# A change to a kernel

A Trainium2 kernel in raw Bass. Each change is traced through the code before it is run; then its result is given, and at the end why.

## The inputs

From the reference program:

~~~python
D_MODEL = 1024
BATCH = 1
SEQ = 256
DEPTH = 1
GRID_W = 64
CTX_LEN = 256
HEAD_DIM = 64
N_Q_HEADS = 8
N_KV_HEADS = 2
Q_PER_KV = N_Q_HEADS // N_KV_HEADS
ATTN_WIDTH = N_Q_HEADS * HEAD_DIM
KV_WIDTH = N_KV_HEADS * HEAD_DIM
WINDOW = 128
BLOCK = 128
ROPE_BASE = 10000.0
ROPE_PAIRS = HEAD_DIM // 4
CONV_WIDTH = D_MODEL // 2
CONV_K = 3
PEER_HEADS = 8
PEER_KEY_DIM = 256
PEER_N_KEYS = 128
PEER_N_EXPERTS = PEER_N_KEYS * PEER_N_KEYS
PEER_TOPK = 16
PEER_CHUNK = 128
N_MOD = 6
EPS = 1e-6
NEG_INF = -1e30
PROJ_SIZES = (ATTN_WIDTH, KV_WIDTH, KV_WIDTH, CONV_WIDTH, CONV_WIDTH, CONV_WIDTH, D_MODEL, D_MODEL)
PROJ_WIDTH = sum(PROJ_SIZES)
PROJ_SPLITS = tuple(int(s) for s in np.cumsum(PROJ_SIZES)[:-1])
KV_START = ATTN_WIDTH
KV_END = ATTN_WIDTH + 2 * KV_WIDTH
DEPTH_2 = 2
N_HEADS = 16
N_KV_HEADS_2 = 4
ROT_DIM = HEAD_DIM // 4
ROPE_THETA = 500000.0
MOBA_BLOCK = 256
MOBA_TOPK = 3
MOBA_QCHUNK = 32
D_FF = 2816
CONV_W = 3
N_A = DEPTH_2 // 2
N_B = DEPTH_2 - N_A
def setup_inputs(seed=0):
    out = dict(first_inputs(seed))
    for name, value in second_inputs(seed + 1).items():
        if name != "x":
            out[name + "_2"] = value
    return out
def setup_inputs(seed=0):
    import zlib
    import numpy as np
    out = dict(_drawn_inputs(seed))
    spreads = {}
    factors = {'attn_sink': 8.0,
     'attn_norm_2': 8.0,
     'kv_norm_2': 8.0,
     'sinks_b_2': 61.225,
     'ffn_norm_2': 4.712,
     'conv_b_2': 8.0,
     'final_norm_2': 8.316}
    for name, (base, spread) in spreads.items():
        noise = np.random.default_rng([zlib.crc32(name.encode()), seed]).standard_normal(out[name].shape)
        drawn = base * np.exp(spread * noise) if base else spread * noise
        out[name] = jnp.asarray(drawn.astype(out[name].dtype))
    for name, factor in factors.items():
        out[name] = (out[name] * factor).astype(out[name].dtype)
    return out
~~~

## The kernel

This version passes the check below. Parts that the changes do not touch are left out, as marked.

~~~python
from contextlib import ExitStack
import numpy as np
import concourse.bass as bass
from concourse import mybir
F32 = mybir.dt.float32
F32R = mybir.dt.float32r
U32 = mybir.dt.uint32
I32 = mybir.dt.int32
ALU = mybir.AluOpType
ACT = mybir.ActivationFunctionType
AX = mybir.AxisListType
P = 128
T = 256
TB = T // P
D = 1024
KT = D // P
# ... lines 17 to 42 left out
SLOTS = 3
CHUNK = 2048
WIDE = 256
# ... lines 46 to 84 left out
def shape_constants():
    c = np.zeros((P, C_END), np.float32)
    c[:, C_IDENT:C_IDENT + P] = np.eye(P)
    for m in range(P):
        d, base = m % HD, m - m % HD
        quarter, half = HD // 4, HD // 2
        first = (d % half) < quarter
# ... lines 92 to 118 left out
        self.eng, self.sem, self.n = eng, sem, 0
        self.before = 0
# ... lines 121 to 134 left out
def build(nc, a, out):
    ctx = ExitStack()
    with ctx:
        def sb(name, shape, dt=F32):
            return ctx.enter_context(nc.sbuf_tensor(name, shape, dt))
        def sem(name):
            return ctx.enter_context(nc.semaphore(name))
# ... lines 142 to 159 left out
        (wlow,) = over(("wlow", [P, SLOTS, CHUNK], F32R))
        wring = sb("wring", [P, SLOTS, CHUNK])
        head_sc, hits = over(("head_sc", [P, TB, PEER_HEADS, 2 * N_KEYS], F32), ("hits", [P, 2, TOPK, TOPK], F32))
        whigh = sb("whigh", [P, SLOTS, CHUNK], F32R)
        g_high, g_low = over(("g_high", [P, FF_TILES, T], F32R), ("g_low", [P, FF_TILES, T], F32R))
        _, c_high, c_low = over(("before_c", [P, 40 * T], F32), ("c_high", [P, KT, T], F32R),
                                ("c_low", [P, KT, T], F32R))
        _, f_high, f_low = over(("before_f", [P, 44 * T], F32), ("f_high", [P, KT, T], F32R),
# ... lines 168 to 172 left out
        a_high, a_low = over(("a_high", [P, KT, T], F32R), ("a_low", [P, KT, T], F32R))
# ... lines 174 to 205 left out
        banks = ctx.enter_context(nc.psum_tensor("banks", [P, 8, 512], F32))
# ... lines 207 to 218 left out
        v2 = arena[:, 2 * KT * T:3 * KT * T].rearrange("p (b n) -> p b n", b=TB)
# ... lines 220 to 228 left out
        mod_sum = spare[:, 0:len(MODS_DVE) * 2 * WIDE].rearrange("p (n s w) -> p n s w", n=len(MODS_DVE), s=2)
# ... lines 230 to 238 left out
        peer_acc = hT[:, :, :].rearrange("p (b k) t -> p b (k t)", b=TB)
# ... lines 240 to 264 left out
        w_rounded, w_split = sem("w_rounded"), sem("w_split")
# ... lines 266 to 286 left out
        dot_ready, gelu_ready, share_ready = sem("dot_ready"), sem("gelu_ready"), sem("share_ready")
        coef_ready, diag_ready = sem("coef_ready"), sem("diag_ready")
        acc_ready, acc_turned, acc_read = sem("acc_ready"), sem("acc_turned"), sem("acc_read")
# ... lines 290 to 296 stand in the diff
        silu_ready, ff_ready = sem("silu_ready"), sem("ff_ready")
        down_made, fall_made = sem("down_made"), sem("fall_made")
        final_rows_in, x_rows_made = sem("final_rows_in"), sem("x_rows_made")
# ... lines 300 to 304 left out
        def mask(first, blocks):
            return const[:, C_MASK + first * P:C_MASK + (first + blocks) * P]
# ... lines 307 to 310 left out
        FIRST_SLOT = 10
        def attention_plan(which):
            heads, each = ((HEADS_1, 2), (HEADS_2, 4), (HEADS_2, 4))[which]
# ... lines 314 to 322 stand in the diff
                                 half=half, last=first + each == 8 * half + 8)
                        group_count[0] += 1
                        g["mask"] = (mask(4 * qb, 4), mask(1 - qb, 1 + qb), mask(9 - qb, 1 + qb))[which]
                        g["bank"] = 6 + qb
                        g["sink0"] = (8 * half, None, 8 + 8 * half)[which]
                        plan["groups"].append(g)
            if which == 0:
                plan.update(q=q1, k=lambda h: kdup1[:, h // 4, :], v=v1, vcol=lambda h: (h // 4) * HD, o=o1)
            elif which == 1:
# ... lines 332 to 334 left out
            groups = plan["groups"]
            def number_quads(g):
                g["quads"] = []
                for _ in range(len(g["heads"]) * g["blocks"] // 4):
                    g["quads"].append((quad_count[0], quad_count[1]))
                    quad_count[0] += 1
                    quad_count[1] += 1
            def number_finish(g):
# ... lines 343 to 349 stand in the diff
                if slot - BACK in plan["at"] and plan["at"][slot - BACK]["last"]:
                    number_finish(plan["at"][slot - BACK])
                if slot - TURN in plan["at"]:
                    number_quads(plan["at"][slot - TURN])
            return plan
        plans = [attention_plan(n) for n in range(3)]
        every_group = [g for plan in plans for g in plan["groups"]]
# ... lines 357 to 360 left out
        def sinks_before(g):
            return sum(f["last"] and f["sink0"] is not None for f in every_group[:g["n"]])
        def exps_before(g):
            return sum(len(f["heads"]) for f in every_group[:g["n"]])
        def norm_bank(norm):
            return banks[:, (4, 5, 4, 6, 7, 6, 6, 6)[norm], 0:T]
        def normed(norm, tiles=KT):
            return norm * KT // 2 + (tiles + 1) // 2
# ... lines 369 to 375 stand in the diff
        fills = [0] * SLOTS
        splits = 0
        def add(src, used, kts=KT, split=True):
            nonlocal splits
            slot = len_of_ring[0] % SLOTS
            len_of_ring[0] += 1
            c = dict(src=src, used=used, slot=slot, kts=kts, landed=16 * (fills[slot] + 1))
            fills[slot] += 1
            if split:
                c["split"] = splits
                splits += 1
            chunks.append(c)
            return c
# ... lines 389 to 391 left out
        for i in in_order:
            in_chunks.append(add(chunk_of(a["w_in"], W_IN_CHUNKS[i]), (proj_made, i) if i else (kv_made, 2)))
        in_chunks[0:2] = in_chunks[1], in_chunks[0]
        out_chunks = [add(chunk_of(w, i), (mix_made, 4 * b + 2 * i + 2), kts=4)
                      for b, w in enumerate((a["w_attn_out"], a["w_conv_out"])) for i in range(2)]
        mix_chunks = [add(chunk_of(a["w_mix_out"], i), (mix_made, 9 + i)) for i in range(4)]
        pq_chunks = [add(chunk_of(a["peer_w_q"], i), (pq_made, i + 1), split=False) for i in range(8)]
        proj2_chunks, wo_chunks, ffn_plan = [], [], []
        for l in range(LAYERS):
            if l == 0:
                srcs = [chunk_of(a["w_qkv_a_2"], i) for i in range(12)]
            else:
                srcs = ([chunk_of(a["w_kv_b_2"], 0)] + [chunk_of(a["w_q_b_2"], i) for i in range(3)] +
# ... lines 405 to 412 stand in the diff
            value = add(chunk_of(a["w_up_2"], up0 + FF_STEPS), (value_made, l * FF_STEPS + 1))
            slots = [gate["slot"], value["slot"], len_of_ring[0] % SLOTS]
            ffn_plan.append(dict(slots=slots, fills=[fills[slots[0]] - 1, fills[slots[1]] - 1, fills[slots[2]]],
                                 split=first))
# ... lines 417 to 421 left out
        to_split = [c for c in chunks if "split" in c]
        def half_views(slot, kts, tensor):
            v = tensor[:, slot, :].rearrange("p (k n) -> p k n", k=kts)
            if kts == 2:
                return [v[:, j, :] for j in range(2)]
            n = CHUNK // kts // 2
            return [v[:, :, j * n:(j + 1) * n] for j in range(2)]
        def ffn_split(l, kind, i, last=False):
            base = 2 * ffn_plan[l]["split"]
# ... lines 431 to 435 left out
        def _(sp):
            held = [None] * SLOTS
            def load(slot, src, used):
                if held[slot] is not None:
# ... lines 440 to 442 left out
            def load_mod(i):
                sp.dma_start(mod_early[i].rearrange("p k n -> p (k n)"), chunk_of(a["w_mod"], i)).then_inc(mod_in[i], 16)
# ... lines 445 to 457 left out
            for l in range(LAYERS + 1):
                while at < len(chunks):
                    c = chunks[at]
                    if c is in_chunks[5]:
                        sp.wait_ge(h_ready, normed(1))
                        sp.dma_start(cT[:, :, :].rearrange("p k t -> p (k t)"), a["peer_sub_keys"]).then_inc(keys_in, 16)
                    if c is proj2_chunks[0][0]:
# ... lines 465 to 467 left out
                    if l < LAYERS and c["used"][0] is value_made:
# ... lines 469 to 472 left out
                def ffn_up(i):
                    for s, made in ((0, gate_made), (1, value_made)):
                        cols = a["w_up_2"][bass.ds(i * P + (2 * l + s) * FF_STEPS * P, P), :]
                        load(slots[s], cols, (made, i + (f0 + 1)))
                def ffn_down(i, slot=slots[2]):
                    rows = a["w_down_2"][bass.ds(i * P + l * FF_STEPS * P, P), :]
# ... lines 479 to 489 left out
            for b in range(TB):
                sp.wait_ge(out_half, 2 * (b + 1))
                sp.dma_start(out[0, b * P:(b + 1) * P, :], tok_a[:, b, :]).then_inc(out_stored, 16)
            sp.wait_ge(out_stored, 16 * TB)
        @block.tensor
        def _(pe):
            high_low = ((a_high, a_low), (c_high, c_low), (f_high, f_low))
            def passes(dst, w, x, k, first, last, w_moves=False):
                (wh, wl), (xh, xl) = w, x
                for n, (l, r) in enumerate(((wh, xh), (wh, xl), (wl, xh))):
# ... lines 500 to 503 left out
            def tile_pair(bank, c, operand, coming=None, only=(0, 1), columns=0):
                for j in only:
                    if columns % 2 == 0:
                        half = j if c["kts"] == KT else columns // 2
                        if j == 0 or c["kts"] == KT:
                            pe.wait_ge(w_split, 2 * c["split"] + half + 1)
# ... lines 510 to 529 left out
            def token_major(dst, c, operand, tb, lo, width):
                for k in range(KT):
                    mm = passes(dst, tuple((lambda k, t=t: t[:, c["slot"], :].rearrange("p (k n) -> p k n", k=KT)
                                            [:, k, lo:lo + width]) for t in (whigh, wlow)),
# ... lines 534 to 547 left out
            def scale_columns(which):
                pe.wait_ge(scale_ready, which + 1)
                for b in range(TB):
# ... lines 551 to 560 left out
            def mod_chunk(p):
                pe.wait_ge(mod_in[MODS_PE[p]], 16)
                for k in range(KT):
                    mm = nc.tensor.matmul(banks[0:2, p % 2, WIDE:2 * WIDE], csil[:, k, :], mod_early[MODS_PE[p]][:, k, :],
# ... lines 565 to 570 left out
            def mod_columns(n):
                pe.wait_ge(mod_added, n + 1)
                for j in range(2):
                    t = 2 * MODS_DVE[n] + j
                    for which in range(2):
                        mm = nc.tensor.matmul(banks[:, 7, 2 * t + which:2 * t + which + 1],
                                              mod_sum[:, n, which, j * P:(j + 1) * P], ones[:, 0:1], start=True,
# ... lines 578 to 589 left out
            def key_value(j, half):
                c = in_chunks[0]
                wh, wl = (t[:, c["slot"], :].rearrange("p (k n) -> p k n", k=KT)[:, :, half * P:(half + 1) * P]
                          for t in (whigh, wlow))
                pe.wait_ge(w_split, 2 * c["split"] + half + 1)
# ... lines 595 to 602 left out
            def score(plan, g):
# ... lines 604 to 606 left out
                if plan["which"] > 0:
                    pe.wait_ge(roped2, (None, 5, 10)[plan["which"]] + g["first"] // 4)
                width = g["blocks"] * P
                each = len(g["heads"]) // 2
                for j, h in enumerate(g["heads"]):
                    base = (h % 2) * HD
                    at = (j % each) * width
                    mm = nc.tensor.matmul(banks[:, 2 + j // each, at:at + width],
                                          plan["q"][base:base + HD, h // 2, g["qb"] * P:(g["qb"] + 1) * P],
                                          plan["k"](h)[base:base + HD, 0:width], start=True, stop=True)
                mm.then_inc(score_made, 1)
            def bank_of(quad):
                if quad >= 2:
# ... lines 620 to 625 stand in the diff
                        at = 4 * n + b
                        if at % g["blocks"] == 0:
                            pe.wait_ge(exp_ready, exps_before(g) + at // g["blocks"] + 1)
# ... lines 629 to 631 left out
            def weigh(plan, g):
                blocks = g["blocks"]
                if g["first"] % 8 == 0 and g["finish_before"] is not None:
# ... lines 635 to 640 stand in the diff
                        at = 4 * n + b
                        h = g["heads"][at // blocks]
                        kb = at % blocks
# ... lines 644 to 648 left out
            def turn_heads(g):
                pe.wait_ge(o_scaled, g["finish"] + 1)
                bank = bank_of(g["finish_quad"])
                for t in range(4):
                    mm = nc.tensor.transpose(banks[:, bank, t * P:(t + 1) * P], tmp[:, g["qb"], t * P:(t + 1) * P],
                                             ident)
                mm.then_inc(quad_turned, 1)
            def attention_slot(plan, slot):
# ... lines 657 to 659 left out
                if slot - WEIGH in at:
                    weigh(plan, at[slot - WEIGH])
                if slot - TURN in at:
# ... lines 663 to 680 stand in the diff
                if slot == 2:
                    for which in range(2):
                        key_value(which, 0)
                        key_value(which, 1)
                if i < 16:
                    if j == 0 and i >= 2:
                        pe.wait_ge(proj_read, i - 1)
                    mm = tile_pair(i % 2, in_chunks[i + 1], high_low[0], (h_ready, 0) if slot == 0 else None, only=(j,))
# ... lines 689 to 708 left out
                if slot == FIRST_SLOT:
# ... lines 710 to 715 left out
            for n, c in enumerate(out_chunks):
# ... lines 717 to 727 left out
            for i, c in enumerate(mix_chunks):
# ... lines 729 to 733 left out
            def key_scores(h):
# ... lines 735 to 737 left out
                for b in range(TB):
# ... lines 739 to 766 left out
            def turn_back(b):
# ... lines 768 to 770 left out
                for g in range(2):
                    for j in range(4):
# ... lines 773 to 775 left out
                        else:
                            nc.tensor.matmul(banks[:, g, j * P:(j + 1) * P], part, ident, start=(j == 0), stop=False,
                                             skip_group_check=True)
                    if b == 0:
                        mm.then_inc(acc_turned, 1)
            def row_by_features(n):
                for g in range(2):
                    for j in range(4):
                        at = D + (4 * g + j) * P
                        mm = nc.tensor.matmul(banks[:, g, j * P:(j + 1) * P], ring[n % RING][:, at:at + P],
                                              diag[:, n % DIAGS, :], start=False, stop=(n == ROWS - 1),
                                              skip_group_check=True)
# ... lines 788 to 815 left out
            for l in range(LAYERS):
                pending = []
                def rotate():
# ... lines 819 to 823 left out
                    if r >= 2:
                        pe.wait_ge(roped2, r - 1)
# ... lines 826 to 830 left out
                def project(n, j):
# ... lines 832 to 836 left out
                    if l == 1:
                        norm = {("k", 0): 4, ("q", 0): 5}.get((kind, c))
# ... lines 839 to 841 left out
                    if kind == "v":
                        if j == 0:
                            pe.wait_ge(w_split, 2 * chunk["split"] + 2)
                            if c == 0:
                                scale_columns(l)
                        mm = token_major(banks[:, m % 2, j * WIDE:(j + 1) * WIDE], chunk, operand, j, 0, WIDE)
                    else:
                        mm = tile_pair(m % 2, chunk, operand,
                                       (h_ready, normed(norm, 0)) if norm and j == 0 else None, only=(j,))
# ... lines 851 to 853 left out
                    if norm is not None and norm != 5:
# ... lines 855 to 858 left out
                    if kind != "v":
                        pending.append(m)
                    m += 1
                plan, chunks2 = plans[1 + l], len(proj2[l])
                for slot in range(plan["slots"]):
                    n, j = divmod(slot, 2)
                    if n < chunks2:
# ... lines 866 to 877 stand in the diff
                    if 0 <= early < 3:
                        pe.wait_ge(o_ready, 4 + 4 * l)
# ... lines 880 to 891 stand in the diff
                        if not (first and l == 0):
                            pe.wait_ge(taken, i + f0)
                        for j in range(2):
                            pe.wait_ge(w_split, ffn_split(l, ("gate", "value")[s], i) + (j + 1))
                            wh, wl = (t[:, slots[s], :].rearrange("p (k n) -> p k n", k=KT)[:, :, j * P:(j + 1) * P]
                                      for t in (whigh, wlow))
                            for k in range(KT):
                                if first and s == 0 and j == 0 and k % 2 == 0:
# ... lines 900 to 905 left out
                        if first and s == 0:
                            norm_sum()
                def down_pair(i, kk, last):
                    pe.wait_ge(w_split, ffn_split(l, "down", i, last) + (kk + 1))
                    weights = (t[:, slots[0 if last else 2], :].rearrange("p (k n) -> p k n", k=2)[:, kk, :]
                               for t in (whigh, wlow))
                    return tuple(weights), tuple(t[:, bass.ds(i * 2 + kk, 1), :].rearrange("p a t -> p (a t)")
                                                 for t in (g_high, g_low))
                def ffn_down(i, first=False, last=False):
                    pe.wait_ge(ff_ready, i + (f0 + 1))
                    for kk in range(2):
                        (wh, wl), (gh, gl) = down_pair(i, kk, last)
                        for t in range(KT):
                            for n, (w, g) in enumerate(((wh, gh), (wh, gl), (wl, gh))):
                                mm = nc.tensor.matmul(banks[:, t // 2, (t % 2) * T:(t % 2 + 1) * T],
                                                      w[:, t * P:(t + 1) * P], g,
                                                      start=(first and t % 2 == 0 and kk == 0 and n == 0),
                                                      stop=(last and kk == 1 and n == 2), skip_group_check=True)
                    mm.then_inc(down_made, 1)
                def ffn_down_banks(i):
                    pe.wait_ge(ff_ready, i + (f0 + 1))
                    halves = [down_pair(i, kk, True) for kk in range(2)]
                    for t in range(KT):
                        for kk, ((wh, wl), (gh, gl)) in enumerate(halves):
                            for n, (w, g) in enumerate(((wh, gh), (wh, gl), (wl, gh))):
                                mm = nc.tensor.matmul(banks[:, t // 2, (t % 2) * T:(t % 2 + 1) * T],
                                                      w[:, t * P:(t + 1) * P], g, start=False,
                                                      stop=(kk == 1 and n == 2), skip_group_check=True)
                        if t % 2:
                            mm.then_inc(fall_made if t < KT - 1 else down_made, 1)
                def x_by_rows():
                    for b in range(TB):
                        for k in range(KT):
                            nc.tensor.matmul(banks[:, 2 * b + k // 4, (k % 4) * P:(k % 4 + 1) * P],
                                             xT[:, k, b * P:(b + 1) * P], ident, start=(k % 4 == 0), stop=False,
                                             skip_group_check=True)
                def down_rows(i, b, kk, last):
                    (wh, wl), (gh, gl) = down_pair(i, kk, last)
                    for g, w in ((gh, wh), (gh, wl), (gl, wh)):
                        for half in range(2):
                            mm = nc.tensor.matmul(banks[:, 2 * b + half, :], g[:, b * P:(b + 1) * P],
                                                  w[:, half * 512:(half + 1) * 512], start=False,
                                                  stop=(last and kk == 1), skip_group_check=True)
                    return mm
                def ffn_down_rows(i, last=False):
                    pe.wait_ge(ff_ready, i + (f0 + 1))
                    if last:
                        for b in range(TB):
                            for kk in range(2):
                                mm = down_rows(i, b, kk, last)
                            mm.then_inc(x_rows_made, 1)
                        return
                    for kk in range(2):
                        for b in range(TB):
                            mm = down_rows(i, b, kk, last)
# ... lines 961 to 977 left out
        def _(act):
# ... lines 979 to 987 left out
            def round_weights(slot, kts, landed_value, only=(0, 1)):
# ... lines 989 to 991 left out
                for j in only:
                    copy(half_views(slot, kts, whigh)[j], half_views(slot, kts, wring)[j]).then_inc(w_rounded, 1)
# ... lines 994 to 1021 left out
            def columns_out(which):
                act.wait_ge(rcol_made, which + 1)
                copy(rcol, banks[:, 7, 0:TB]).then_inc(rcol_read, 1)
            def rows_out(i):
# ... lines 1026 to 1028 left out
                copy(mod_row[:, i % 2, :], banks[0:2, i % 2, WIDE:2 * WIDE]).then_inc(mod_row_read, 1)
# ... lines 1030 to 1045 left out
            def shift(dst, count, group, which, high=None):
                for k in range(KT):
# ... lines 1048 to 1050 left out
                    ins.then_inc(shifted_x if high is not None else shifted, 1)
# ... lines 1052 to 1142 left out
            for g in range(4):
                if g < 2:
                    round_next()
                if g >= 2:
                    for j in (2 * g - 4, 2 * g - 3):
                        act.wait_ge(merge_made, j + 1)
                        pair = slice(2 * j, 2 * j + 2)
                        copy(a_high[:, pair, :], merged[:, pair, :]).then_inc(merge_rounded, 1)
# ... lines 1151 to 1154 left out
            def scores_out(h):
                act.wait_ge(ps_made, h + 1)
                copy(head_sc[:, :, h, :], banks[:, 4 + h % 2, :].rearrange("p (b n) -> p b n", b=TB)).then_inc(ps_read, 1)
# ... lines 1158 to 1212 left out
            for l in range(LAYERS):
                if l == 0:
                    act.wait_ge(gain_ready, 1)
                    round_gained(4, gain2, a_high)
# ... lines 1217 to 1229 left out
                else:
                    query = next(split_next)
                    round_gained(12, vcol[:, V_KVN:V_KVN + KT], f_high, range(3))
                    round_weights(query["slot"], KT, query["landed"], only=(0,))
                    round_gained(12, vcol[:, V_KVN:V_KVN + KT], f_high, (3,))
                    round_weights(query["slot"], KT, query["landed"], only=(1,))
                    square(xT, x_part, 12)
                    round_gained(12, vcol[:, V_ATTN + KT:V_ATTN + 2 * KT], a_high)
                    sqrt(6)
                    round_next()
                def projected(n):
# ... lines 1241 to 1246 left out
                    if kind == "v":
                        for b in range(TB):
                            ins = nc.scalar.activation(v2[:, b, c * WIDE:(c + 1) * WIDE],
                                                       banks[:, m % 2, b * WIDE:(b + 1) * WIDE], ACT.Copy,
                                                       scale=rcol[:, b:b + 1])
                        ins.then_inc(proj2_read, 1)
                    else:
                        if r >= 2:
                            act.wait_ge(roped2, r - 1)
# ... lines 1256 to 1258 left out
                plan, chunks2 = plans[1 + l], len(proj2[l])
                for slot in range(plan["slots"]):
# ... lines 1261 to 1267 stand in the diff
                    if j == 1 and n < chunks2:
                        round_next()
                for _ in range(2):
# ... lines 1271 to 1274 left out
                round_weights(value["slot"], KT, value["landed"], only=(0,))
                round_gained(*to_ffn, (3,))
                round_weights(value["slot"], KT, value["landed"], only=(1,))
# ... lines 1278 to 1282 left out
                def begin(i, s, first):
                    taken, begun = ((gate_taken, gate_begun), (value_taken, value_begun))[s]
                    if not first:
# ... lines 1286 to 1294 left out
                def ffn(i, first=False, last=False):
                    begin(i, 0, first)
# ... lines 1297 to 1300 left out
                    begin(i, 1, first)
# ... lines 1302 to 1310 left out
                ffn(0, first=(l == 0))
# ... lines 1312 to 1316 left out
            for b in range(TB):
# ... lines 1318 to 1334 left out
        def _(pool):
            for n, tile in enumerate(DOT_TILES):
# ... lines 1337 to 1354 left out
            pool.wait_ge(wo_made, 4 * LAYERS)
            pool.dma_start(final_rows, a["final_rows"]).then_inc(final_rows_in, 16)
        @block.vector
        def _(dve):
# ... lines 1359 to 1362 left out
            def angles():
# ... lines 1364 to 1377 left out
                V.tensor_scalar(tmp[:, 0, T:2 * T], turns, -1.0, float(np.pi / 2), ALU.mult, ALU.add).then_inc(angles_ready, 1)
            split_next = iter(to_split)
            def low_weights(slot, kts, count, only=(0, 1)):
                for j, (w, high, low) in enumerate(zip(*(half_views(slot, kts, t) for t in (wring, whigh, wlow)))):
# ... lines 1382 to 1384 left out
                    V.tensor_tensor(low, w, high.bitcast(F32), ALU.subtract).then_inc(w_split, 1)
            def low_next():
                c = next(split_next, None)
                if c is not None:
                    low_weights(c["slot"], c["kts"], 2 * c["split"])
# ... lines 1390 to 1472 left out
            def rope_key():
# ... lines 1474 to 1477 left out
                V.tensor_tensor(kraw[:, 0:T], kraw[:, 0:T], tmp[:, 0, 0:T], ALU.add).then_inc(roped, 1)
            def rope_query(g):
# ... lines 1480 to 1486 left out
                V.tensor_tensor(pair, pair, t, ALU.add).then_inc(roped, 1)
# ... lines 1488 to 1508 left out
            def maxima(g):
                n, heads, width = g["n"], len(g["heads"]), g["blocks"] * P
                lo, each = g["first"] % 8, len(g["heads"]) // 2
# ... lines 1512 to 1534 left out
                    V.tensor_tensor(sinkexp[:, g["half"], g["qb"], :], lowered[:, g["half"], g["qb"], :],
                                    sinks[:, g["sink0"]:g["sink0"] + 8], ALU.subtract).then_inc(sink_shifted, 1)
            def normalise(g):
                half, qb = g["half"], g["qb"]
                dve.wait_ge(exp_ready, exps_before(g) + len(g["heads"]))
# ... lines 1540 to 1547 left out
                V.tensor_tensor(tmp[:, qb, :].rearrange("p (h d) -> p h d", h=8),
                                banks[:, g["bank"], :].rearrange("p (h d) -> p h d", h=8),
                                inverse[:, qb, :].unsqueeze(2).to_broadcast([P, 8, HD]), ALU.mult).then_inc(o_scaled, 1)
# ... lines 1551 to 1602 left out
            for g in range(8):
# ... lines 1604 to 1611 left out
                else:
# ... lines 1613 to 1615 left out
                    V.tensor_tensor(flat(merged[:, sl, :]), flat(merged[:, sl, :]), tmp[:, g % 2, :],
                                    ALU.add).then_inc(merge_made, 1)
                    if g > 4:
                        for j in (g - 5, g - 4)[:1 + (g == 7)]:
                            pair = slice(2 * j, 2 * j + 2)
                            dve.wait_ge(merge_rounded, j + 1)
                            low_pair(flat(a_low[:, pair, :]), flat(merged[:, pair, :]),
                                     flat(a_high[:, pair, :])).then_inc(merge_ready, 1)
# ... lines 1624 to 1745 left out
            def turned_in(b):
# ... lines 1747 to 1756 left out
                if b < TB - 1:
# ... lines 1758 to 1780 left out
            low_next()
            turned_in(1)
            dve.wait_ge(gain_ready, 1)
            low_gained(2, gain2, a_high, a_low)
            low_next()
            def table_scale(which):
                step.mark(V.tensor_tensor(turn[:, 0, :], cos2[:, :], rstd[:, which, :], ALU.mult))
                step.link(V.tensor_tensor(turn[:, 1, :], sin2[:, :], rstd[:, which, :], ALU.mult))
            def both_norms():
# ... lines 1790 to 1793 left out
                low_next()
# ... lines 1795 to 1807 left out
            for l in range(LAYERS):
# ... lines 1809 to 1811 left out
                else:
                    low_gained(5, vcol[:, V_ATTN + KT:V_ATTN + 2 * KT], a_high, a_low)
                    low_next()
# ... lines 1815 to 1817 left out
                def rope_chunk(n):
# ... lines 1819 to 1830 left out
                    V.tensor_tensor(dst, dst, t, ALU.add).then_inc(roped2, 1)
                    r += 1
                plan, chunks2 = plans[1 + l], len(proj2[l])
                for slot in range(plan["slots"]):
# ... lines 1835 to 1839 left out
                    attention_slot(plan, slot)
                    if j == 1 and n < chunks2:
                        low_next()
# ... lines 1843 to 1848 stand in the diff
                    dve.wait_ge(wo_made, 4 * l + g + 1)
# ... lines 1850 to 1862 stand in the diff
                norm_inverse(5 + 2 * l)
                over_tiles = rstd[:, 1, :].unsqueeze(1).to_broadcast([P, 2, T])
                f0, slots = l * FF_STEPS, ffn_plan[l]["slots"]
# ... lines 1866 to 1871 left out
                def taps(i, s, count):
                    begun, done = ((gate_begun, gate_done), (value_begun, value_done))[s]
                    dve.wait_ge(begun, i + (f0 + 1))
                    for back in (1, 2):
                        tap0 = V_CONVW + (l * CONV_W + 2 - back) * 2 * FF_TILES + s * FF_TILES
                        for j in range(2):
                            ins = V.scalar_tensor_tensor(
                                out=cbuf[:, s, j, back:T], in0=ubuf[:, s, j, 0:T - back],
                                scalar=vcol[:, bass.ds(i * 2 + (tap0 + j), 1)], in1=cbuf[:, s, j, back:T],
                                op0=ALU.mult, op1=ALU.add)
# ... lines 1882 to 1886 left out
                def ffn(i, last=False):
# ... lines 1888 to 1902 left out
                    if last:
                        low_weights(slots[0], 2, ffn_split(l, "down", i, last), only=(0,))
# ... lines 1905 to 1907 left out
                    low_weights(slots[0 if last else 2], 2, ffn_split(l, "down", i, last), only=(1,) if last else (0, 1))
# ... lines 1909 to 1913 left out
                low_next()
                if l == LAYERS - 1:
                    break
                for g in range(4):
                    dve.wait_ge(*((fall_made, g + 1) if g < 3 else (down_made, FF_STEPS)))
                    ins = V.tensor_tensor(flat(xT[:, 2 * g:2 * g + 2, :]), banks[:, g, :],
                                          flat(xT[:, 2 * g:2 * g + 2, :]), ALU.add)
# ... lines 1921 to 1926 left out
                low_next()
            dve.wait_ge(final_rows_in, 16)
            for b in range(TB):
                dve.wait_ge(x_rows_made, b + 1)
                for half in (1, 0):
                    if half == 0:
                        dve.wait_ge(rows_squared, 2 * b + 1)
                    cols = slice(half * 512, (half + 1) * 512)
# ... lines 1935 to 1942 left out
def vectors(v):
    order = [v["c"][0], v["c_ctx"], v["b_mod"][0], v["norm1_g"][0], v["norm2_g"][0], v["final_g"], v["conv_w"][0],
             v["kv_norm_2"], v["final_norm_2"], None, v["attn_norm_2"], v["ffn_norm_2"], v["conv_b_2"], None,
             v["conv_w_2"]]
    rows, at = [], 0
    for part, end in zip(order, [8, V_BMOD, V_N1, V_N2, V_FINAL1, V_CONV1, V_KVN, V_FINAL2, V_FINAL2 + KT, V_ATTN, V_FFN,
                                 V_CONVB, V_CONVB + LAYERS * 2 * FF_TILES, V_CONVW, V_END]):
        rows.append(np.zeros((end - at, P), np.float32) if part is None else part.reshape(end - at, P))
        at = end
    sinks = np.concatenate([v["attn_sink"][0], v["sinks_b_2"][0]])
    return np.ascontiguousarray(np.concatenate([np.concatenate(rows).T, np.tile(sinks, (P, 1))], axis=1))
def feature_major(x):
    return np.ascontiguousarray(x.reshape(T, KT, P).transpose(2, 1, 0)).reshape(P, KT * T)
# ... lines 1956 to 1962 stand in the diff
def row_chunks(w):
    w = w.reshape(-1, 2, P, D)
    return np.ascontiguousarray(w.transpose(0, 2, 1, 3)).reshape(-1, CHUNK)
def kernel(**inputs):
# ... lines 1967 to 1969 left out
    arrays = {name: np.ascontiguousarray(inputs[name]) for name in NAMES}
    arrays["w_mod_t"] = np.ascontiguousarray(inputs["w_mod"][0][:, 2 * D:].T)
    arrays["c_rows"] = np.ascontiguousarray(np.tile(inputs["c"], (P, 1)))
    arrays["final_rows"] = np.ascontiguousarray(np.tile(inputs["final_norm_2"].reshape(1, D), (P, 1)))
    arrays["const"] = shape_constants()
    arrays["vectors"] = vectors(inputs)
    arrays["x"], arrays["ctx"] = feature_major(inputs["x"][0]), feature_major(inputs["ctx"][0])
    arrays["peer_sub_keys"] = np.ascontiguousarray(
        inputs["peer_sub_keys"][0].reshape(2 * PEER_HEADS, N_KEYS, P).transpose(2, 0, 1)).reshape(P, 2 * PEER_HEADS * N_KEYS)
# ... lines 1979 to 1985 stand in the diff
        feed[f"in_{name}"] = v
        aps[name] = nc.dram_tensor(f"in_{name}", v.shape, mybir.dt.from_np(v.dtype), kind="ExternalInput").ap()
# ... lines 1988 to 1991 left out
~~~

## The check

Each version is built for the chip and then run in the instruction-level simulator with its race detector on. The run must end, and the outputs must be finite and agree with the reference within bounds. A version can fail by a data race, a semaphore race, a deadlock, NaN or inf, wrong values, a read of memory that it has not written, or a refusal by the build. The simulator fills memory that was never written with NaN and refuses most reads of bytes that still belong to an earlier tile.

## Change 1, to the kernel above

~~~diff
--- before.py
+++ after.py
@@ -290,7 +290,7 @@
         proj2_made, proj2_read = sem("proj2_made"), sem("proj2_read")
         rot2_made, roped2 = sem("rot2_made"), sem("roped2")
         dup2_made, dup2_read = sem("dup2_made"), sem("dup2_read")
-        wo_made, wo_read = sem("wo_made"), sem("wo_read")
+        wo_made, wo_used = sem("wo_made"), sem("wo_used")
         gate_made, value_made = sem("gate_made"), sem("value_made")
         gate_begun, value_begun = sem("gate_begun"), sem("value_begun")
         gate_done, value_done = sem("gate_done"), sem("value_done")
@@ -314,9 +314,13 @@
             plan = dict(groups=[], which=which, high=a_high, low=a_low)
             if which == 0:
                 plan.update(high=o_high, low=o_low)
-            for half in range(heads // 8):
-                for qb in range(TB):
-                    for first in range(8 * half, 8 * half + 8, each):
+            order = [(half, qb, first) for half in range(heads // 8) for qb in range(TB)
+                     for first in range(8 * half, 8 * half + 8, each)]
+            if which > 0:
+                order = [(first // 8, qb, first) for first in range(0, heads, each) for qb in range(TB)]
+            for half, qb, first in order:
+                if True:
+                    if True:
                         blocks = 4 if which == 0 else qb + 1
                         heads_in = list(range(first, first + each, 2)) + list(range(first + 1, first + each, 2))
                         g = dict(n=group_count[0], first=first, heads=heads_in, qb=qb, blocks=blocks,
@@ -343,7 +347,7 @@
                 g["finish"], g["finish_quad"] = finish_count[0], quad_count[0]
                 finish_count[0] += 1
                 quad_count[0] += 1
-            plan["first"], apart = ((FIRST_SLOT, 2), (16, 1), (9, 1))[which]
+            plan["first"], apart = ((FIRST_SLOT, 2), (14, 1), (7, 1))[which]
             plan["at"] = {plan["first"] + apart * n: g for n, g in enumerate(groups)}
             plan["slots"] = max(plan["at"]) + BACK + 2
             for slot in range(plan["slots"]):
@@ -369,7 +373,7 @@
         proj2 = [[("q", n) for n in range(4)] + [("k", n) for n in range(4)] + [("v", n) for n in range(4)],
                  [("k", 0)] + [("q", n) for n in range(3)] + [("v", 0), ("q", 3)]]
         def rot_bank(r):
-            return 0 if r == 12 else 4 + r % 2
+            return {7: 6, 11: 6, 12: 0}.get(r, 4 + r % 2)
         def chunk_of(w, n):
             return w[n * P:(n + 1) * P, :]
         chunks = []
@@ -405,8 +409,8 @@
                         [chunk_of(a["w_kv_b_2"], 1), chunk_of(a["w_q_b_2"], 3)])
             done = sum(len(c) for c in proj2_chunks)
             proj2_chunks.append([add(src, (proj2_made, done + i + 1)) for i, src in enumerate(srcs)])
-            wo_chunks.append([add(chunk_of((a["w_o_a_2"], a["w_o_b_2"])[l], i), (wo_made, 4 * l + i + 1))
-                              for i in range(4)])
+            wo_chunks.append([add(chunk_of((a["w_o_a_2"], a["w_o_b_2"])[l], i),
+                                  (wo_used, 3 * l + i + 1) if i < 3 else (wo_made, 4 * l + 4), kts=2) for i in range(4)])
             first = splits
             up0 = l * 2 * FF_STEPS
             gate = add(chunk_of(a["w_up_2"], up0), (gate_made, l * FF_STEPS + 1))
@@ -620,6 +624,8 @@
                     pe.wait_ge(quad_copied, quad - 1)
                 return 4 + quad % 2
             def turn_probs(g):
+                if g is plans[1]["groups"][0] or g is plans[2]["groups"][0]:
+                    pe.wait_ge(roped2, 7 if g is plans[1]["groups"][0] else 11)
                 for n, (quad, _e) in enumerate(g["quads"]):
                     bank = bank_of(quad)
                     for b in range(4):
@@ -635,6 +641,7 @@
                     pe.wait_ge(o_scaled, g["finish_before"] + 1)
                 if plan["which"] > 0:
                     pe.wait_ge(proj2_read, (None, 9 + g["first"] // 4, 17)[plan["which"]])
+                    pe.wait_ge(roped2, (None, 8, 12)[plan["which"]])
                 for n, (quad, e) in enumerate(g["quads"]):
                     pe.wait_ge(quad_copied, quad + 1)
                     for b in range(4):
@@ -663,18 +670,32 @@
                     turn_probs(at[slot - TURN])
                 if slot in at:
                     score(plan, at[slot])
-            def wo_part(l, g, half):
-                c = wo_chunks[l][g]
-                for j in range(2):
-                    pe.wait_ge(w_split, 2 * c["split"] + j + 1)
-                    for k in range(4 * half, 4 * half + 4):
-                        for n, (w, x) in enumerate(((whigh, a_high), (whigh, a_low), (wlow, a_high))):
-                            mm = nc.tensor.matmul(
-                                banks[:, g, j * T:(j + 1) * T],
-                                w[:, c["slot"], :].rearrange("p (k n) -> p k n", k=KT)[:, k, j * P:(j + 1) * P],
-                                x[:, k, :], start=(half == 0 and j == 0 and k == 0 and n == 0),
-                                stop=(k == KT - 1 and n == 2), skip_group_check=True)
-                return mm
+            def wo_rows(l, i, only=(0, 1)):
+                c = wo_chunks[l][i]
+                halves = []
+                for kk in only:
+                    pe.wait_ge(w_split, 2 * c["split"] + kk + 1)
+                    halves.append([t[:, c["slot"], :].rearrange("p (k n) -> p k n", k=2)[:, kk, :]
+                                   for t in (whigh, wlow)])
+                def product(t, kk, w):
+                    at, k = slice(t * P, (t + 1) * P), 2 * i + kk
+                    for n, (w, x) in enumerate(((w[0], a_high), (w[0], a_low), (w[1], a_high))):
+                        mm = nc.tensor.matmul(banks[:, t // 2, (t % 2) * T:(t % 2 + 1) * T], w[:, at], x[:, k, :],
+                                              start=(k == 0 and t % 2 == 0 and n == 0), stop=(k == KT - 1 and n == 2),
+                                              skip_group_check=True)
+                    return mm
+                if i == 3:
+                    for t in range(KT):
+                        for kk, w in zip(only, halves):
+                            mm = product(t, kk, w)
+                        if t % 2:
+                            mm.then_inc(wo_made, 1)
+                    return
+                for kk, w in zip(only, halves):
+                    for t in range(KT):
+                        mm = product(t, kk, w)
+                if only[-1] == 1:
+                    mm.then_inc(wo_used, 1)
             plan = plans[0]
             for slot in range(plan["slots"]):
                 i, j = divmod(slot, 2)
@@ -866,12 +887,13 @@
                         project(n, j)
                     if slot == 2 * chunks2:
                         rotate()
-                    if l == 1 and slot == 7:
+                    if l == 1 and slot == 5:
                         pe.wait_ge(roped2, 9)
                         for kv in range(KV_HEADS_2):
                             nc.tensor.matmul(banks[:, 6 + kv // 2, (kv % 2) * T:(kv % 2 + 1) * T],
                                              const[:, C_DUP + (kv % 2) * P:C_DUP + (kv % 2 + 1) * P], k2[:, kv // 2, :],
                                              start=True, stop=True).then_inc(dup2_made, 1)
+                    if l == 1 and slot == plan["first"]:
                         pe.wait_ge(dup2_read, 1)
                     attention_slot(plan, slot)
                     early = slot - (plan["first"] + 11)
@@ -880,12 +902,10 @@
                         pe.wait_ge(roped2, r)
                         pe.wait_ge(proj2_read, m)
                         pe.wait_ge(score_read, plan["groups"][-1]["n"] + 1)
-                        wo_part(l, early, 0)
+                        wo_rows(l, min(early, 1), ((0, 1), (0,), (1,))[early])
                 pe.wait_ge(o_ready, 6 + 4 * l)
-                for g in range(4):
-                    if g == 3:
-                        wo_part(l, 3, 0)
-                    wo_part(l, g, 1).then_inc(wo_made, 1)
+                wo_rows(l, 2)
+                wo_rows(l, 3)
                 slots, f0 = ffn_plan[l]["slots"], l * FF_STEPS
                 def ffn_up(i, first=False):
                     for s, made, taken in ((0, gate_made, gate_taken), (1, value_made, value_taken)):
@@ -1261,7 +1281,7 @@
                     n, j = divmod(slot, 2)
                     if j == 1 and n < chunks2:
                         projected(n)
-                    if l == 1 and slot == 7:
+                    if l == 1 and slot == 5:
                         act.wait_ge(dup2_made, 4)
                         copy(flat(kdup2[:, :, :]), banks[:, 6:8, :].rearrange("p b n -> p (b n)")).then_inc(dup2_read, 1)
                     attention_slot(plan, slot)
@@ -1843,6 +1863,8 @@
                     if l == 0 and slot == 7:
                         x_out()
                 m += chunks2
+                for _ in range(2):
+                    low_next()
                 dve.wait_ge(x_scaled, 1)
                 to_ffn = (3, 6)[l], vcol[:, V_FFN + l * KT:V_FFN + (l + 1) * KT], f_high, f_low
                 for g in range(4):
@@ -1850,13 +1872,9 @@
                     ins = V.tensor_tensor(flat(xT[:, 2 * g:2 * g + 2, :]), banks[:, g, :],
                                           flat(xT[:, 2 * g:2 * g + 2, :]), ALU.add)
                     ins.then_inc(x_part, 1)
-                    if g == 0:
-                        low_next()
-                    else:
+                    if g > 0:
                         dve.wait_ge(x_part, 8 + 8 * l + g)
                         low_group(*to_ffn, g - 1)
-                    if g == 1:
-                        low_next()
                 dve.wait_ge(x_part, 12 + 8 * l)
                 low_group(*to_ffn, 3)
                 low_next()
@@ -1956,7 +1974,7 @@
 NAMES = ["w_mod", "w_in", "w_attn_out", "w_conv_out", "w_mix_out", "peer_w_q", "w_qkv_a_2", "w_o_a_2", "w_kv_b_2",
          "w_q_b_2", "w_o_b_2", "w_up_2", "w_down_2"]
 COLUMN_CHUNKS = {"w_mod": WIDE, "w_in": WIDE, "w_attn_out": 512, "w_conv_out": 512, "w_mix_out": WIDE, "peer_w_q": WIDE,
-                 "w_qkv_a_2": WIDE, "w_kv_b_2": WIDE, "w_q_b_2": WIDE, "w_o_a_2": WIDE, "w_o_b_2": WIDE, "w_up_2": WIDE}
+                 "w_qkv_a_2": WIDE, "w_kv_b_2": WIDE, "w_q_b_2": WIDE, "w_up_2": WIDE}
 def column_chunks(w, width):
     w = w.reshape(-1, w.shape[-2] // P, P, w.shape[-1] // width, width)
     return np.ascontiguousarray(w.transpose(0, 3, 2, 1, 4)).reshape(-1, CHUNK)
@@ -1979,7 +1997,8 @@
     arrays["positions_2"] = np.ascontiguousarray(np.tile(inputs["positions_2"], (P, 1)))
     for name, width in COLUMN_CHUNKS.items():
         arrays[name] = column_chunks(arrays[name], width)
-    arrays["w_down_2"] = row_chunks(arrays["w_down_2"])
+    for name in ("w_down_2", "w_o_a_2", "w_o_b_2"):
+        arrays[name] = row_chunks(arrays[name])
     arrays["peer_uv"] = np.concatenate([inputs["peer_u"][0], inputs["peer_v"][0]], axis=1)
     aps, feed = {}, {}
     for name, v in arrays.items():
~~~

### Trace

1. The diff in order, no judgement.
 - Semaphore `wo_read` becomes `wo_used`.
 - For plans 1 and 2, group order becomes head-major: `first` outer, `qb` inner.
 - Plan starts move from 16 to 14 and from 9 to 7.
 - `rot_bank` sends r=7 and r=11 to PSUM bank 6.
 - The four `wo` chunks become `kts=2`, freed by `wo_used` (three) or `wo_made` (the fourth).
 - `turn_probs` gains a wait on `roped2` 7 or 11; `weigh` gains one on 8 or 12.
 - `wo_part` becomes `wo_rows`, row chunks into banks 0-3.
 - The key duplication moves from slot 7 to 5 on TensorE and ScalarE; its `dup2_read` wait goes to slot `plan["first"]`.
 - VectorE's two `low_next` calls move ahead of `x_scaled`.
 - `w_o_a_2` and `w_o_b_2` go through `row_chunks`.

2. Is `wo_read` still needed? Every printed wait on the output projection uses `wo_made` or `x_part`. No printed line names `wo_read` except the one replaced. Unprinted lines cannot be checked.

3. New order with 16 heads, `each` 4: (half,qb,first) = (0,0,0),(0,1,0),(0,0,4),(0,1,4),(1,0,8),(1,1,8),(1,0,12),(1,1,12). `last` holds for groups 2, 3, 6, 7, where it was 1, 3, 5, 7. Finishes still run half 0 qb 0, half 0 qb 1, half 1 qb 0, half 1 qb 1. Plan 0 gives two finishes, so `o_ready` 4+4l still means half 0 of both query blocks (4, then 8), and 6+4l means all. Banks `6 + qb` now accumulate in alternation, but they are different banks, so one group's clear leaves the other's bits alone.

4. Bank reuse between halves: group 4 enters bank 6 two groups after group 2 closes it; formerly the distance was three. The guard is `pe.wait_ge(o_scaled, g["finish_before"] + 1)`, taken when `first % 8 == 0`, which is true for groups 4 and 5. Safety against overwriting closes if `finish_before` follows the bank; its assignment is not printed. Could the wait deadlock? That needs VectorE's `normalise` of group 2 to sit behind work that needs TensorE past `weigh(4)`. The WEIGH and BACK values and VectorE's slot order are left out, so this stays an open risk.

5. Rotations against probability quads in banks 4 and 5. Layer 0 ropes r=0..7. r=5 is bank 5, r=6 bank 4, r=7 now bank 6. The first quad waits `roped2` 7, so r=0..6 have been read. In layer 1, r=8 is bank 4, r=9 bank 5, r=10 bank 4, r=11 bank 6, r=12 bank 0. The wait on 11 covers r=8..10. No rotation in bank 4 or 5 remains after either wait.

6. Bank 6 against `weigh`: r=7 is read once `roped2` reaches 8, and r=11 at 12, and exactly those are waited on. Layer 1's duplication fills banks 6 and 7 at slot 5; r=11 belongs to chunk 3, projected in slots 6 and 7, so its rotation can come only after slot 7's projection. The wait on `dup2_read` is at slot 7. The rotation of r=10 goes to bank 4. Closed if the rotation follows in a later slot, as the one-chunk `pending` delay suggests.

7. Bank 7: `scale_columns` writes it at the first value chunk (slot 16 in layer 0, 8 in layer 1). `weigh` waits `proj2_read` 9 or 17, an increment ScalarE issues on a copy that uses `rcol`; ScalarE is strict FIFO, so the column read came earlier.

8. Do the earlier starts wait on work not yet issued? Layer 0 scores at slots 14..21. Group 0 needs `roped2` 5, group 4 (slot 18) 7, group 6 (slot 20) 8; k chunk 7 is projected at 14 and 15. Values: chunks 8, 9, 10, 11 finish at slots 17, 19, 21, 23, needed by `weigh` of groups 0, 2, 4, 6 at 14, 16, 18, 20 plus WEIGH. This holds for WEIGH of at least 3; the value is unseen, though `early` reaching `first + 13` inside `plan["slots"]` needs BACK at least 5. Layer 1: heads 12..15 are scored at slots 13 and 14 with `roped2` 13, and `rotate()` for r=12 stands at slot 12. Key duplication at slot 5 needs `roped2` 9, the chunk of slots 0 and 1.

9. `wo_rows` data. `row_chunks` gives row 256i+128kk+p at `[p, kk, col]`. The product uses `k = 2 * i + kk`, matching `x[:, k, :]`. For `kts == 2`, `half_views` returns the two kk planes, and `w_split` is awaited as `2 * c["split"] + kk + 1`. The stationary slice is 128x128, the moving one 128x256, the output 256 fp32 columns inside one bank. The loop over `w` reads the tuple before `w` is rebound.

10. Accumulation: for k=0, t=0 the start clears bank 0's bits over the whole 2 KiB bank, as the Trainium skill's PSUM page states; t=1 has no start, finds clear bits and overwrites. Its later passes add. Banks 1-3 repeat this with t=2,4,6. k=1..7 add. No other start falls in banks 0-3 meanwhile: projections end at slots 23 and 11, before `first + 11` = 25 and 18.

11. Banks at the first write: `proj2_read` m covers projection reads in banks 0 and 1, `roped2` r covers r=12 in bank 0, and `score_read` of the last group covers banks 2 and 3, since each group's score writes both. All three waits are inside the `early` branch. Operands: early chunks 0 and 1 use k=0..3, half 0, under `o_ready` 4+4l.

12. Counts: early 0 increments `wo_used`, early 1 does not (only kk 0), early 2 does, `wo_rows(l, 2)` does: three per layer, matching `3 * l + i + 1`. Chunk 3 adds four to `wo_made`, one per bank. VectorE reads bank g after increment g+1 while TensorE is already in bank g+1. Matmuls complete in order, so the last one's increment covers weight use.

13. VectorE's moved `low_next`: layer 0 splits 18 chunks; 12 in the loop and three after it imply a lead of three. The moved two are therefore `wo` 3 and the gate. Their slots come free at `wo_used` 1 and 2, both inside TensorE's slot loop, with ScalarE's `for _ in range(2)` rounding them. Neither needs VectorE's later additions. The value chunk needs `wo_used` 3, from `wo_rows(l, 2)`, before its own `low_next`. Layer 1 has 12 chunks, six in the loop: the same lead. No cycle is visible.

14. No certain fault follows from the printed lines. The riskiest new access is the rotation into bank 6, closed by `pe.wait_ge(roped2, (None, 8, 12)[plan["which"]])`. The residual risk is a deadlock through the tighter `o_scaled` distance of step 4 or the slot offsets of step 8. The forecast is a pass.

Verdict before the run: it passes the check (chance of passing: 79 in 100).

### Result

The version passed the check.

## Why change 1 passed

A near version deadlocked:

~~~text
DeadlockException: Deadlock detected!
simulate(): machine quiescent with 19 timeline(s) still parked — deadlock:
  core 0 I-11036: parked on SemWait { wait: SyncWait { sync_type: semaphore, id: 219, ant_name: Some("wo_made"), wait_mode: sem_ge_imm, wait_value: Some(8), wait_reg: None }, receive_overhead_ns: 8 }
  core 0 I-13329: parked on SemWait { wait: SyncWait { sync_type: semaphore, id: 219, ant_name: Some("wo_made"), wait_mode: sem_ge_imm, wait_value: Some(1), wait_reg: None }, receive_overhead_ns: 7 }
[cut]
~~~

From that version to this one:

~~~diff
--- before.py
+++ after.py
@@ -1864,4 +1864,6 @@
                         x_out()
                 m += chunks2
+                for _ in range(2):
+                    low_next()
                 dve.wait_ge(x_scaled, 1)
                 to_ffn = (3, 6)[l], vcol[:, V_FFN + l * KT:V_FFN + (l + 1) * KT], f_high, f_low
@@ -1871,11 +1873,7 @@
                                           flat(xT[:, 2 * g:2 * g + 2, :]), ALU.add)
                     ins.then_inc(x_part, 1)
-                    if g == 0:
-                        low_next()
-                    else:
+                    if g > 0:
                         dve.wait_ge(x_part, 8 + 8 * l + g)
                         low_group(*to_ffn, g - 1)
-                    if g == 1:
-                        low_next()
                 dve.wait_ge(x_part, 12 + 8 * l)
                 low_group(*to_ffn, 3)
~~~

The easiest place to break was VectorE's order around `wo_made`. With row chunks, each output bank needs all eight k, so the first `wo_made` comes only in `wo_rows(l, 3)`, which waits on `w_split` for the fourth output chunk. That split is VectorE work. The loop's 12 `low_next` calls in layer 0 (six in layer 1), on a lead of three, end at the third output chunk; the fourth and the gate are the two calls that this version makes in `for _ in range(2): low_next()` before `dve.wait_ge(wo_made, 4 * l + g + 1)`.

In the near version these calls stood in the g == 0 and g == 1 branches, behind that wait. TensorE then needed a split that VectorE would make only after a TensorE increment. The message shows a wait for `wo_made` 1, likely VectorE's at l = 0, g = 0, and one for 8, likely `pool.wait_ge(wo_made, 4 * LAYERS)`, a follower. The other parked lines are cut.

Column chunks protected the old placement: bank 0 came from chunk 0 alone, already split. The new early calls can finish because the two slots are freed by `wo_used` 1 and 2, given in TensorE's slot loop. The rule comes from the code: a wait must not precede, on its queue, work its increment needs.

On a chip. No chip run of this version is shown, and a pass in the simulator leaves that open.

The trace in hindsight. The forecast was right. Step 13 decided it, with step 12: the two moved splits are the fourth output chunk and the gate, their slots come free at `wo_used` 1 and 2, and "Neither needs VectorE's later additions". It did not spell out the cycle that the old placement would make, and step 14 named the bank 6 rotation as riskiest instead. Steps 4, 6 and 8 rested on unprinted values of `finish_before`, WEIGH and BACK and on the guessed `pending` delay; step 13 relied on the unprinted body of ScalarE's `for _ in range(2)`. The pass settles, for the simulator, the doubts about deadlock in steps 4 and 8. No second fault was named.

To carry over. When a product's weight chunks change from columns to rows of the contraction, every output completes only after the last chunk, so check that no engine waits for the first output before it has done its own preparation of that last chunk.
